# A change to a kernel

A Trainium2 kernel in raw Bass. Each change is traced through the code before it is run; then its result is given, and at the end why.

## The inputs

From the reference program:

~~~python
D_MODEL = 1024
BATCH = 1
SEQ = 512
DEPTH = 1
DEC_BATCH = 8
DEC_SEQ = 1
PAST_LEN = 4096
PAGE_SIZE = 128
D_A = D_MODEL
H_A = 8
DK_A = D_A // H_A
DV_A = D_A // H_A
D_B = D_MODEL
P_B = 64
H_B = D_B // P_B
N_STATE = 128
G_B = 2
CONV_W = 4
D_CONV_A = 2 * D_A
D_CONV_B = D_B + 2 * G_B * N_STATE
D_MIX = D_A + D_B
SPLIT_SIZES = (D_A, D_A, D_A, D_A, H_A, H_A, D_B, D_CONV_B, H_B)
D_PROJ = sum(SPLIT_SIZES)
CHUNK = 128
PEER_HEADS = 8
N_KEYS = 128
N_EXPERTS = N_KEYS * N_KEYS
D_KEY = 256
PEER_TOPK = 16
PEER_BLOCK = 256
EPS = 1e-6
kernel_name = 'hymba_mlstm_ssd_peer_step'
~~~

The reference program's inputs, by name, type and shape:

~~~text
x_prompt: float32 [1, 512, 1024]
x_sample: float32 [8, 1, 1024]
c_prompt: float32 [1, 1024]
c_sample: float32 [8, 1024]
state_mlstm_c: float32 [1, 8, 8, 128, 128]
state_mlstm_n: float32 [1, 8, 8, 128]
state_mlstm_m: float32 [1, 8, 8]
state_mlstm_conv: float32 [1, 8, 3, 2048]
state_ssm: float32 [1, 8, 16, 64, 128]
state_ssm_conv: float32 [1, 8, 3, 1536]
w_ada: float32 [1, 1024, 6144]
b_ada: float32 [1, 6144]
norm1_g: float32 [1, 1024]
norm2_g: float32 [1, 1024]
w_in: float32 [1, 1024, 6688]
mlstm_gate_b: float32 [1, 2, 8]
conv_a_w: float32 [1, 4, 2048]
conv_a_b: float32 [1, 2048]
mlstm_norm_g: float32 [1, 1024]
conv_b_w: float32 [1, 4, 1536]
conv_b_b: float32 [1, 1536]
dt_bias: float32 [1, 16]
a_log: float32 [1, 16]
d_skip: float32 [1, 16]
ssm_norm_g: float32 [1, 1024]
w_out: float32 [1, 2048, 1024]
peer_w_query: float32 [1, 1024, 2048]
peer_sub_keys: float32 [1, 2, 128, 128]
peer_u: float32 [1, 16384, 1024]
peer_v: float32 [1, 16384, 1024]
final_norm_g: float32 [1024]
~~~

## The kernel

This version passes the check below. Parts that the changes do not touch are left out, as marked.

~~~python
from contextlib import ExitStack
import concourse.bass as bass
from concourse import mybir
F32 = mybir.dt.float32
F32R = mybir.dt.float32r
BF16 = mybir.dt.bfloat16
U32 = mybir.dt.uint32
ALU = mybir.AluOpType
ACT = mybir.ActivationFunctionType
AX_X = mybir.AxisListType.X
P = 128
D = 1024
KD = D // P
T = 512
B = 8
N = T + B
HN = N // 2
L = 128
NC = T // L
H_A = 8
H_B = 16
# ... lines 22 to 24 left out
NQ, NK, NV, NO, NZ, NX = 0, 8, 16, 24, 32, 40
SLOTS = 52
IG0, Z0, DT0 = 4096, 4112, 6672
# ... lines 28 to 33 left out
KSCALE = float(P) ** -0.5
V_BADA, V_N1, V_N2, V_CAW = 0, 48, 56, 64
V_CAB, V_CBW, V_CBB, V_GA, V_GB, V_GF = 128, 144, 192, 204, 212, 220
NVEC = 228
class Chain:
    def __init__(self, engine, sem):
        self.engine, self.sem, self.n = engine, sem, 0
    def __call__(self, instruction):
        self.n += 1
        instruction.then_inc(self.sem, 1)
        self.engine.wait_ge(self.sem, self.n)
    def take(self, vector):
        pass
# ... lines 47 to 51 left out
    def sem(self, name):
        self.semaphores.append(self.nc.alloc_semaphore(name=name))
        return self.semaphores[-1]
# ... lines 55 to 58 left out
def halves(t):
    return t.rearrange("p (a n) -> p a n", a=2)
def setup_phase(nc, A, S):
# ... lines 62 to 67 stand in the diff
        zeroed, consts, turned, moved, moved_c = sem("zeroed"), sem("consts"), sem("turned"), sem("moved"), sem("moved_c")
        pool_own = sem("pool_own_set")
        loads = [
# ... lines 71 to 90 left out
        block = ctx.enter_context(nc.Block())
        @block.sync
        def _(sp):
            for tile, at, src in loads:
                sp.dma_start(rows[at:at + src.shape[0], tile, :], src).then_inc(rows_in, 16)
# ... lines 96 to 99 left out
            for at, col, n in ((0, IG0, 8), (32, IG0 + 8, 8), (64, DT0, 16)):
                sp.dma_start(S.wg[:, :, at:at + n], wi[:, :, col:col + n]).then_inc(small_in, 16)
            for row, src in enumerate((A["mlstm_gate_b"][0, 0], A["mlstm_gate_b"][0, 1])):
                sp.dma_start(S.col[0:H_A, row:row + 1], src.rearrange("(a b) -> a b", b=1)).then_inc(small_in, 16)
            for row, name in ((2, "dt_bias"), (3, "a_log"), (4, "d_skip")):
                sp.dma_start(S.col[0:H_B, row:row + 1], A[name][0].rearrange("(a b) -> a b", b=1)).then_inc(small_in, 16)
# ... lines 106 to 108 left out
        def _(pool):
            own = Chain(pool, pool_own)
            own(nc.gpsimd.memset(S.ident[:, :], 0.0))
            nc.gpsimd.affine_select(out=S.ident[:, :], in_=S.ident[:, :], compare_op=ALU.not_equal, fill=1.0,
# ... lines 113 to 115 left out
            own(nc.gpsimd.memset(S.far[:, :], 0.0))
            own(nc.gpsimd.affine_select(out=S.far[:, :], in_=S.far[:, :], compare_op=ALU.is_ge, fill=FAR,
                                        base=0, pattern=[[1, P]], channel_multiplier=-1))
# ... lines 119 to 124 stand in the diff
            nc.vector.tensor_copy(S.vec[:, P:NVEC], ps[0][:, P:P + 100])
            nc.vector.tensor_copy(S.xT[:, :, T:N].rearrange("p k b -> p b k"),
                                  ps[0][:, 384:448].rearrange("p (b k) -> p b k", k=KD))
            nc.vector.tensor_copy(S.n0[:, :], ps[0][:, 448:512]).then_inc(moved, 1)
            nc.vector.tensor_copy(S.cbufa[:, 0:384], ps[1][:, 0:384])
            nc.vector.tensor_copy(S.cbufb[:, 0:128], ps[1][:, 384:512])
            nc.vector.tensor_copy(S.cbufb[:, 128:288], ps[2][:, 0:160]).then_inc(moved, 1)
# ... lines 132 to 143 stand in the diff
            pe.wait_ge(rows_in, 16 * len(loads))
            for t in range(10):
                h = height[t]
                mm = nc.tensor.transpose(ps[t // 4][:, t % 4 * P:t % 4 * P + h], rows[0:h, t, :], S.ident[0:h, 0:h])
# ... lines 148 to 156 left out
def project(nc, name, runs, w, K, X, width, evict):
    cols = 4096 // K
    per = cols // P
    wv = w.rearrange("(k p) n -> p k n", p=P)
    with Phase(nc) as ctx:
        wb = [ctx.enter_context(nc.sbuf_tensor(f"wb{i}_{name}", [P, K, cols], F32)) for i in range(2)]
        ps = [ctx.enter_context(nc.psum_tensor(f"ps{i}_{name}", [P, 2, 512], F32)) for i in range(2)]
        w_in = [ctx.sem(f"w_in{i}_{name}") for i in range(2)]
        product = ctx.sem(f"product_{name}")
        evicted = ctx.sem(f"evicted_{name}")
        block = ctx.enter_context(nc.Block())
        def over_runs(engine, step):
            pairs = 0
            for col, n, chunk in runs:
                with engine.Fori(0, n) as i:
                    for j in range(2):
                        step(i, pairs, j, col, chunk)
                pairs += n
        @block.sync
        def _(sp):
            def load(i, pairs, j, col, _):
                sp.wait_ge(product, 2 * per * i + per * (2 * pairs + j + 1))
                sp.dma_start(wb[j][:, :, :], wv[:, :, bass.ds(i * (2 * cols) + (col + j * cols), cols)]).then_inc(w_in[j], 16)
            over_runs(sp, load)
        @block.tensor
        def _(pe):
            pe.sem_inc(product, 2 * per)
            def multiply(i, pairs, j, *_):
# ... lines 185 to 203 left out
def project_split(nc, name, runs, w, XH, XL, out):
    per = 2
    cols = per * P
    wv = w.rearrange("(k p) n -> p k n", p=P)
    with Phase(nc) as ctx:
        sb = lambda n, s, d=F32: ctx.enter_context(nc.sbuf_tensor(f"{n}_{name}", s, d))
        wb = [sb(f"wb{i}", [P, KD, cols]) for i in range(2)]
        wH = [sb(f"wH{i}", [P, KD, P], F32R) for i in range(2)]
        wL = [sb(f"wL{i}", [P, KD, P], F32R) for i in range(2)]
        ps = [ctx.enter_context(nc.psum_tensor(f"ps{i}_{name}", [P, 2, 512], F32)) for i in range(2)]
        w_in = [ctx.sem(f"w_in{i}_{name}") for i in range(2)]
        high, low, product, evicted = (ctx.sem(f"{n}_{name}") for n in ("high", "low", "product", "evicted"))
        block = ctx.enter_context(nc.Block())
        def over_runs(engine, step):
            pairs = 0
            for col, n, chunk in runs:
                with engine.Fori(0, n) as i:
                    for j in range(2):
                        step(i, pairs, j, col, chunk)
                pairs += n
        @block.sync
        def _(sp):
            def load(i, pairs, j, col, _):
                sp.wait_ge(low, 2 * per * i + per * (2 * pairs + j + 1))
                sp.dma_start(wb[j][:, :, :], wv[:, :, bass.ds(i * (2 * cols) + (col + j * cols), cols)]).then_inc(w_in[j], 16)
            over_runs(sp, load)
        @block.scalar
        def _(act):
            def move_high(i, pairs, j, *_):
                act.wait_ge(w_in[j], 16 * i + 16 * (pairs + 1))
                for m in range(per):
                    act.wait_ge(product, 2 * per * i + (2 * per * pairs + j * per + m + 1))
                    nc.scalar.activation(wH[m][:, :, :], wb[j][:, :, m * P:(m + 1) * P], ACT.Copy).then_inc(high, 1)
            over_runs(act, move_high)
        @block.gpsimd
        def _(pool):
            pool.sem_inc(low, 2 * per)
            def move_low(i, pairs, j, *_):
                for m in range(per):
                    pool.wait_ge(high, 2 * per * i + (2 * per * pairs + j * per + m + 1))
                    nc.gpsimd.tensor_tensor(wL[m][:, :, :], wb[j][:, :, m * P:(m + 1) * P], wH[m][:, :, :].bitcast(F32), ALU.subtract).then_inc(low, 1)
            over_runs(pool, move_low)
        @block.tensor
        def _(pe):
            pe.sem_inc(product, 2)
            def multiply(i, pairs, j, *_):
                for m in range(per):
                    c = 2 * per * pairs + j * per + m
                    pe.wait_ge(low, 2 * per * i + (c + 1 + 2 * per))
                    pe.wait_ge(evicted, 2 * per * i + (c + 1))
                    for h in range(2):
                        tok = slice(h * HN, (h + 1) * HN)
# ... lines 256 to 259 left out
                    mm.then_inc(product, 1)
            over_runs(pe, multiply)
        @block.vector
        def _(dve):
            dve.sem_inc(evicted, 2)
            def move(i, pairs, j, _, chunk):
                for m in range(per):
                    c = j * per + m
                    dve.wait_ge(product, 2 * per * i + (2 * per * pairs + c + 1 + 2))
# ... lines 269 to 320 stand in the diff
        ps = ctx.enter_context(nc.psum_tensor(f"ps_{name}", [P, 2, 512], F32))
        squared, summed, scaled, rooted = (ctx.sem(f"{n}_{name}") for n in ("squared", "summed", "scaled", "rooted"))
        act_own = ctx.sem(f"act_own_{name}")
        dve_own = ctx.sem(f"dve_own_{name}")
        block = ctx.enter_context(nc.Block())
        @block.scalar
        def _(act):
# ... lines 328 to 334 left out
            nc.scalar.activation(S.rb[:, :], S.rb[:, :], ACT.Exp, scale=-0.5).then_inc(rooted, 1)
        @block.tensor
        def _(pe):
            for k in range(n_chunks):
                pe.wait_ge(squared, k + 1)
                for h in range(2):
                    mm = nc.tensor.matmul(ps[:, h, 0:HN], S.ones[:, :], sq[:, k % 2, h * HN:(h + 1) * HN],
                                          start=(k == 0), stop=(k == n_chunks - 1))
                mm.then_inc(summed, 1)
        @block.vector
        def _(dve):
            dve.wait_ge(summed, n_chunks)
            nc.vector.tensor_scalar(halves(S.rb[:, :]), ps[:, :, 0:HN], 1.0 / (n_chunks * P), EPS, ALU.mult, ALU.add).then_inc(scaled, 1)
            dve.wait_ge(rooted, 1)
            finish(dve, Chain(dve, dve_own))
# ... lines 350 to 362 left out
def gates_phase(nc, A, S, R, O):
    with Phase(nc) as ctx:
        sem = ctx.sem
        sb = lambda n, s: ctx.enter_context(nc.sbuf_tensor(n, s, F32))
# ... lines 367 to 383 left out
        acted, zeroed, dve_own, act_own, pool_own = sem("acted"), sem("zeroed_gate"), sem("dve_own_gate"), sem("act_own_gate"), sem("pool_own_gate")
        rowed, columned, expanded, spread, out_done = sem("rowed"), sem("columned"), sem("expanded"), sem("spread"), sem("gate_out")
        block = ctx.enter_context(nc.Block())
        @block.gpsimd
        def _(pool):
            own = Chain(pool, pool_own)
            own(nc.gpsimd.memset(pick[:, :, :], 0.0))
            for at in (0, 32):
                own(nc.gpsimd.affine_select(out=pick[:, :, :], in_=pick[:, :, :], compare_op=ALU.not_equal, fill=1.0,
                                            base=-at, pattern=[[-1, H_B], [0, P]], channel_multiplier=1))
            own(nc.gpsimd.tensor_copy(S.pick[:, :, :], pick[:, :, :]))
# ... lines 395 to 427 left out
        def _(dve):
# ... lines 429 to 445 left out
            for c in range(NC):
                at = slice(c * L, (c + 1) * L)
# ... lines 448 to 450 left out
            for c in range(NC):
                at = slice(c * L, (c + 1) * L)
# ... lines 453 to 469 left out
            v.tensor_copy(S.mP[:, :], mc[:, NC:NC + 1]).then_inc(rowed, 2)
            dve.wait_ge(acted, 2)
            v.tensor_tensor(xa[:, :, :], bcast(va[:, :], 1, H_A), bcast(S.ident[0:H_A, 0:H_A], 2, 28), ALU.mult)
            v.tensor_tensor(xb[:, :, :], bcast(vb[:, :], 1, H_B), bcast(S.ident[0:H_B, 0:H_B], 2, 21), ALU.mult).then_inc(expanded, 1)
# ... lines 474 to 481 left out
            v.tensor_copy(S.bb[:, :, :].rearrange("p a b -> p (a b)"), pb[:, 1, 0:336]).then_inc(spread, 1)
        @block.sync
        def _(sp):
            sp.wait_ge(rowed, 2)
            sp.dma_start(O["p_m"][0, 0].rearrange("(h a) -> h a", a=1), S.mP[:, :]).then_inc(out_done, 16)
            sp.dma_start(O["s_m"][0].rearrange("b h -> h b"), S.mS[:, :], allow_slow_non_contiguous=True).then_inc(out_done, 16)
            sp.wait_ge(out_done, 32)
def conv_phase(nc, A, S, O):
    with Phase(nc) as ctx:
# ... lines 491 to 577 stand in the diff
            sp.wait_ge(out_done, 16 * 6)
def mlstm_phase(nc, S, R, O):
    with Phase(nc) as ctx:
        sem = ctx.sem
        sb = lambda n, s: ctx.enter_context(nc.sbuf_tensor(n, s, F32))
# ... lines 583 to 592 left out
        bank = lambda n: ctx.enter_context(nc.psum_tensor(n, [P, 512], F32))
# ... lines 594 to 597 left out
        ones_set, squared, centred, var_ready, rooted, normed, hturned, hmoved, dve_own, act_own, n_out, o_done = (
            sem(n + "_ml") for n in ("ones_set", "squared", "centred", "var_ready", "rooted", "normed", "hturned", "hmoved", "dve_own", "act_own", "n_out", "out_done"))
        block = ctx.enter_context(nc.Block())
        q, k, v = (lambda h, c, s=s: S.proj[:, s + h, c * L:(c + 1) * L] for s in (NQ, NK, NV))
        col = lambda c, quantity, h: S.cols[:, c, quantity, h:h + 1]
# ... lines 603 to 731 left out
        def _(sp):
            sp.wait_ge(c_ready, NC * H_A)
            sp.dma_start(O["p_c"][0, 0].rearrange("h d v -> d h v"), C[:, :, 0:P]).then_inc(o_done, 16)
            sp.wait_ge(n_out, 2)
            sp.dma_start(O["p_n"][0, 0], S.nrow[:, :]).then_inc(o_done, 16)
            sp.wait_ge(o_done, 32)
def ssd_phase(nc, S, R, O):
    with Phase(nc) as ctx:
        sem = ctx.sem
        sb = lambda n, s: ctx.enter_context(nc.sbuf_tensor(n, s, F32))
# ... lines 742 to 750 left out
        bank = lambda n: ctx.enter_context(nc.psum_tensor(n, [P, 512], F32))
        a, cb, py = ([bank(f"{n}{i}_ssd") for i in range(2)] for n in ("a", "cb", "py"))
# ... lines 753 to 756 left out
        block = ctx.enter_context(nc.Block())
        tok = lambda slot, c: S.proj[:, slot, c * L:(c + 1) * L]
        col = lambda c, quantity, h: S.cols[:, c, quantity, h:h + 1]
# ... lines 760 to 879 left out
        def _(sp):
            for g in range(G_B):
                sp.wait_ge(m["so_ready"], g + 1)
                sp.dma_start(O["p_ssm"][0, 0, HG * g:HG * (g + 1)].rearrange("(f a) p n -> (a p) f n", a=2), so[:, :, :]).then_inc(m["o_done"], 16)
            sp.wait_ge(m["o_done"], 16 * G_B)
# ... lines 885 to 888 left out
        sem = ctx.sem
        sb = lambda n, s: ctx.enter_context(nc.sbuf_tensor(n, s, F32))
# ... lines 891 to 898 left out
        nrow = sb("nrow_sm", [64, P])
# ... lines 900 to 905 left out
        block = ctx.enter_context(nc.Block())
# ... lines 907 to 993 left out
            V.tensor_tensor(brow[32:32 + B, :], ph[0:B, :], brow[0:B, :].bitcast(F32), ALU.subtract).then_inc(m["rows"], 1)
# ... lines 995 to 1074 left out
JG = 4
# ... lines 1076 to 1082 left out
        block = ctx.enter_context(nc.Block())
        @block.vector
        def _(dve):
            own = Chain(dve, own_s)
            for k in range(KD):
                nc.vector.scalar_tensor_tensor(out=S.xT[:, k, 0:T], in0=src[:, k, 0:T], scalar=S.mod[:, gate + k, 0:1],
                                               in1=S.xT[:, k, 0:T], op0=ALU.mult, op1=ALU.add)
            own(nc.vector.tensor_tensor(t[:, :, :], src[:, :, T:N], S.mod[:, gate:gate + KD, 1:9], ALU.mult))
            own(nc.vector.tensor_tensor(S.xT[:, :, T:N], S.xT[:, :, T:N], t[:, :, :], ALU.add))
def split_phase(nc, name, src, XH, XL, gates_of=None):
    S = gates_of
    with Phase(nc) as ctx:
        high, low, gated, moved = (ctx.sem(f"{n}_{name}") for n in ("high", "low", "gated", "moved"))
        ps = ctx.enter_context(nc.psum_tensor(f"ps_{name}", [P, 2, 512], F32))
        block = ctx.enter_context(nc.Block())
        @block.scalar
        def _(act):
            for k in range(KD):
                nc.scalar.activation(XH[:, k, :], src[:, k, :], ACT.Copy).then_inc(high, 1)
            if S:
                act.wait_ge(gated, 1)
                nc.scalar.activation(halves(S.gate[:, :]), ps[0:96, :, 0:HN], ACT.Copy).then_inc(moved, 1)
        @block.tensor
        def _(pe):
            if S:
                for h in range(2):
                    for k in range(KD):
                        mm = nc.tensor.matmul(ps[0:96, h, 0:HN], S.wg[:, k, :], src[:, k, h * HN:(h + 1) * HN],
                                              start=(k == 0), stop=(k == KD - 1))
                mm.then_inc(gated, 1)
        @block.vector
        def _(dve):
            for k in range(KD):
                dve.wait_ge(high, k + 1)
                nc.vector.tensor_tensor(XL[:, k, :], src[:, k, :], XH[:, k, :].bitcast(F32), ALU.subtract).then_inc(low, 1)
            dve.wait_ge(low, KD)
# ... lines 1119 to 1123 left out
        ps = [ctx.enter_context(nc.psum_tensor(f"ps_sc{i}", [P, 4, P], F32)) for i in range(4)]
        pk = ctx.enter_context(nc.psum_tensor("pk_sc", [P, 4, P], F32))
        keys_in, keys_t, keys_s, gathered, scored, kept = (ctx.sem(n + "_sc") for n in ("keys_in", "keys_t", "keys_s", "gathered", "scored", "kept"))
        block = ctx.enter_context(nc.Block())
        @block.sync
        def _(sp):
            sp.dma_start(keys[:, :, :], A["peer_sub_keys"][0].rearrange("j k d -> k j d")).then_inc(keys_in, 16)
            sp.wait_ge(keys_in, 16)
        @block.vector
        def _(dve):
            nc.vector.tensor_copy(qs[:, :, :, :].rearrange("p j h b -> p h j b"),
                                  qry[:, :, T:N].rearrange("p (h j) b -> p h j b", j=2)).then_inc(gathered, 1)
# ... lines 1136 to 1164 left out
    LINKS = 19
    def __init__(self, nc, S, name, ctx, rows, H, lists=None):
        sb = lambda n, s, d=F32: ctx.enter_context(nc.sbuf_tensor(f"{n}_{name}", s, d))
        self.nc, self.S, self.H, self.rows = nc, S, H, rows
        self.lists = lists if lists is not None else sb("lists", [rows, 2 * H, NKEY])
        self.top = sb("top", [rows, 2 * H, TOPK])
# ... lines 1171 to 1181 left out
        self.sum = sb("sum", [rows, H])
    def best_of(self, own, half, values, work, top, idx, n):
        V = self.nc.vector
        at = slice(8 * half, 8 * half + 8)
        src = work if half else values
# ... lines 1187 to 1201 left out
        V, n, H = self.nc.vector, self.rows, self.H
# ... lines 1203 to 1224 left out
        V = self.nc.vector
# ... lines 1226 to 1228 left out
        V = self.nc.vector
# ... lines 1230 to 1233 left out
        V = self.nc.vector
# ... lines 1235 to 1242 left out
        self.engine, self.sem, self.i, self.links, self.n = engine, sem, i, links, 0
# ... lines 1244 to 1253 left out
        sb = lambda n, s, d=F32: ctx.enter_context(nc.sbuf_tensor(f"{n}_{name}", s, d))
        self.nc, self.S, self.base, self.pairs, self.bufs, self.dram = nc, S, base, pairs, bufs, hidden_dram
# ... lines 1256 to 1265 left out
        self.turned, self.high, self.low, self.hidden, self.gelued = (ctx.sem(f"{n}_{name}") for n in ("turned", "high", "low", "hidden", "gelued"))
    def load(self, sp, i, p):
        b, per = p % self.bufs, self.pairs // self.bufs
        sp.wait_ge(self.turned, 4 * self.pairs * i + 4 * (p + 1))
        sp.dma_start(self.u[b][:, :, :], self.uv[:, bass.ds(i * (2 * self.pairs) + 2 * (self.base + p), 2), :]).then_inc(self.u_in[b], 16)
# ... lines 1271 to 1273 left out
        p, b, per = u // 2, u // 2 % self.bufs, self.pairs // self.bufs
# ... lines 1275 to 1282 left out
        S = self.S
# ... lines 1284 to 1293 left out
    def move_high(self, act, i, u):
        for x in range(2):
            act.wait_ge(self.turned, 2 * self.units * i + (2 * u + x + 1 + 4 * self.bufs))
            if x == 0:
                act.wait_ge(self.hidden, 2 * self.units * i + (2 * u + 2))
            self.nc.scalar.activation(self.utH[u % 2][:, 4 * x:4 * x + 4, :], self.pt[x][:, :, :], ACT.Copy).then_inc(self.high, 1)
    def gelu(self, act, i, u):
        b, per = u // 2 % self.bufs, self.pairs // self.bufs
# ... lines 1302 to 1320 left out
    def move_low(self, dve, i, u):
        for x in range(2):
            dve.wait_ge(self.high, 2 * self.units * i + (2 * u + x + 1))
            self.nc.vector.tensor_tensor(self.utL[u % 2][:, 4 * x:4 * x + 4, :], self.pt[x][:, :, :],
                                         self.utH[u % 2][:, 4 * x:4 * x + 4, :].bitcast(F32), ALU.subtract).then_inc(self.low, 1)
def topk_phase(nc, A, S, hidden_dram):
    with Phase(nc) as ctx:
        H = Hidden(nc, A, S, "tk", ctx, 0, PAIRS_TK, 3, hidden_dram)
        K = TopK(nc, S, "tk", ctx, P, PH)
# ... lines 1330 to 1337 left out
        block = ctx.enter_context(nc.Block())
        U = H.units
# ... lines 1340 to 1452 left out
def gate_matrix_phase(nc, A, S, gates, hidden_dram):
    QUADS = (0, 1, 2, 2, 2, 2, 2, 2)
# ... lines 1455 to 1457 left out
    with Phase(nc) as ctx:
        H = Hidden(nc, A, S, "gm", ctx, NC * PAIRS_TK, PAIRS_GM, 2, hidden_dram)
        sb = lambda n, s: ctx.enter_context(nc.sbuf_tensor(n, s, F32))
# ... lines 1461 to 1463 left out
        ps = [ctx.enter_context(nc.psum_tensor(f"ps_gm{i}", [P, 4, P], F32)) for i in range(BANKS)]
        picks, hot, multiplied, staged, stored = (ctx.sem(n + "_gm") for n in ("picks", "hot", "multiplied", "staged", "stored"))
        block = ctx.enter_context(nc.Block())
        gv = gates.rearrange("g i b e -> i b g e")
        U = H.units
        first = [sum(QUADS[:u]) for u in range(U + 1)]
        @block.sync
        def _(sp):
            with sp.Fori(0, NTB) as i:
                for p in range(PAIRS_GM):
                    H.load(sp, i, p)
# ... lines 1475 to 1541 left out
def value_phase(nc, A, S, gates, hidden_dram):
    with Phase(nc) as ctx:
        sem = ctx.sem
        sb = lambda n, s, d=F32: ctx.enter_context(nc.sbuf_tensor(n, s, d))
# ... lines 1546 to 1550 left out
        wH = [sb(f"wH{i}", [P, JG, N], F32R) for i in range(2)]
        wL = [sb(f"wL{i}", [P, JG, N], F32R) for i in range(2)]
        po = [ctx.enter_context(nc.psum_tensor(f"po_v{i}", [P, 2, 512], F32)) for i in range(4)]
        v_in, a_in, g_in = ([sem(f"{n}_in{i}_v") for i in range(2)] for n in "vag")
        high, low, weighted, w_high, w_low, mixed, added, zero = (
            sem(n + "_v") for n in ("high", "low", "weighted", "w_high", "w_low", "mixed", "added", "zero"))
        block = ctx.enter_context(nc.Block())
# ... lines 1558 to 1620 left out
        def _(pe):
            pe.sem_inc(mixed, 2 * KD)
            with pe.Fori(0, NG // 2) as i:
                for s in range(2):
                    for kp in range(KD // 2):
                        pe.wait_ge(added, 2 * KD * i + (KD * s + 2 * kp + 2 + KD))
                        for j in range(JG):
# ... lines 1628 to 1630 left out
                            for x in range(2):
                                k = 2 * kp + x
                                cols = slice(k * P, (k + 1) * P)
                                for h in range(2):
                                    tok = slice(h * HN, (h + 1) * HN)
# ... lines 1636 to 1640 left out
def output_phase(nc, S, O, y):
    with Phase(nc) as ctx:
        st = [ctx.enter_context(nc.sbuf_tensor(f"st_out{i}", [P, 2, 512], F32)) for i in range(2)]
        ps = [ctx.enter_context(nc.psum_tensor(f"ps_out{i}", [P, 2, 512], F32)) for i in range(2)]
        turned, moved, done = (ctx.sem(n + "_out") for n in ("turned", "moved", "done"))
        block = ctx.enter_context(nc.Block())
# ... lines 1647 to 1656 left out
        def _(act):
            for t, (_, n, _) in enumerate(tiles):
                act.wait_ge(turned, t + 1)
                if t >= 2:
                    act.wait_ge(done, 16 * (t - 1))
                nc.scalar.activation(st[t % 2][0:n], ps[t % 2][0:n], ACT.Copy).then_inc(moved, 1)
        @block.sync
        def _(sp):
            for t, (_, n, dst) in enumerate(tiles):
                sp.wait_ge(moved, t + 1)
                sp.dma_start(dst, st[t % 2][0:n].rearrange("p a b -> p (a b)")).then_inc(done, 16)
                sp.wait_ge(done, 16 * (t + 1))
class Buffers:
    pass
def program(nc, A, O, gates, hidden_dram):
    S, R = Buffers(), Buffers()
    with ExitStack() as whole:
        def sb(ctx, name, shape, dt=F32):
            t = ctx.enter_context(nc.sbuf_tensor(name, shape, dt))
            return t
        S.ident = sb(whole, "ident", [P, P])
        S.ones = sb(whole, "ones", [P, P])
        S.iota = sb(whole, "iota", [P, P])
        S.vec = sb(whole, "vec", [P, NVEC])
        S.mod = sb(whole, "mod", [P, 48, 9])
        S.rb = sb(whole, "rb", [P, N])
        S.gs = sb(whole, "gs", [P, KD, 9])
        S.xT = sb(whole, "xT", [P, KD, N])
        with ExitStack() as mixers:
            S.far = sb(mixers, "far", [P, P])
            S.wg = sb(mixers, "wg", [P, KD, 96])
# ... lines 1688 to 1694 stand in the diff
            S.ea = sb(mixers, "ea", [H_B, 1])
            S.mS = sb(mixers, "mS", [H_A, B])
            S.mP = sb(mixers, "mP", [H_A, 1])
            S.cols = sb(mixers, "cols", [P, NC, 8, H_B])
            S.ba = sb(mixers, "ba", [P, H_A, 28])
            S.bb = sb(mixers, "bb", [P, H_B, 21])
            S.nrow = sb(mixers, "nrow", [H_A, P])
            setup_phase(nc, A, S)
            modulation_phase(nc, A, S)
            S.proj = sb(mixers, "proj", [P, SLOTS, N])
            with ExitStack() as ctx:
                hT = S.proj[:, SLOTS - KD:SLOTS, :]
                hH = sb(ctx, "hH_in", [P, KD, N], F32R)
# ... lines 1708 to 1714 stand in the diff
            R.dt = sb(mixers, "row_dt", [H_B, N])
            R.split_M = sb(mixers, "split_M", [SPLIT, T], F32R)
            R.split_cum = sb(mixers, "split_cum", [SPLIT, T], F32R)
            S.pick = sb(mixers, "pick", [SPLIT, H_B, P], F32R)
            gates_phase(nc, A, S, R, O)
            conv_phase(nc, A, S, O)
            mlstm_phase(nc, S, R, O)
            ssd_phase(nc, S, R, O)
            sample_phase(nc, A, S, O)
            def gain(dve, own):
                for k in range(KD):
                    last = nc.vector.scalar_tensor_tensor(out=S.proj[:, NZ + k, :], in0=S.proj[:, NZ + k, :], scalar=S.vec[:, V_GB + k:V_GB + k + 1],
                                                          in1=S.rb[:, :], op0=ALU.mult, op1=ALU.mult)
                own(last)
            norm_phase(nc, "ssm", S, lambda k: S.proj[:, NZ + k, :], KD, gain)
            mixed = lambda c, bank: nc.scalar.activation(S.proj[:, bass.ds(c + NK, 1), :].rearrange("p c (a n) -> p (c a) n", a=2), bank[:, :, 0:HN], ACT.Copy)
# ... lines 1731 to 1734 left out
            S.hH = sb(experts, "hH", [P, KD, N], F32R)
            S.hL = sb(experts, "hL", [P, KD, N], F32R)
# ... lines 1737 to 1767 left out
def kernel(**inputs):
# ... lines 1769 to 1773 left out
    arrays, ins, outs = {}, {}, {}
# ... lines 1775 to 1778 left out
    for i, (name, shape) in enumerate(_OUTS):
        outs[name] = nc.dram_tensor(f"out_{i}_dram", shape, F32, kind="ExternalOutput").ap()
# ... lines 1781 to 1785 left out
~~~

## The check

Each version is built for the chip and then run in the instruction-level simulator with its race detector on. The run must end, and the outputs must be finite and agree with the reference within bounds. A version can fail by a data race, a semaphore race, a deadlock, NaN or inf, wrong values, a read of memory that it has not written, or a refusal by the build. The simulator fills memory that was never written with NaN and refuses most reads of bytes that still belong to an earlier tile.

## Change 1, to the kernel above

~~~diff
--- before.py
+++ after.py
@@ -62,6 +62,7 @@
     with Phase(nc) as ctx:
         sem = ctx.sem
         rows = ctx.enter_context(nc.sbuf_tensor("rows", [P, 11, P], F32))
+        sil = ctx.enter_context(nc.sbuf_tensor("sil", [P, KD, 10], F32))
         xrow = ctx.enter_context(nc.sbuf_tensor("xrow", [P, NC, D], F32))
         ps = [ctx.enter_context(nc.psum_tensor(f"ps_set{i}", [P, 512], F32)) for i in range(8)]
         rows_in, x_in, small_in = sem("rows_in"), sem("x_in"), sem("small_in")
@@ -119,6 +120,7 @@
         @block.vector
         def _(dve):
             nc.vector.memset(S.wg[:, :, :], 0.0).then_inc(zeroed, 1)
+            nc.vector.memset(sil[:, :, :], 0.0)
             nc.vector.memset(S.ones[:, :], 1.0)
             dve.wait_ge(turned, 3)
             nc.vector.tensor_copy(S.vec[:, 0:P], ps[0][:, 0:P])
@@ -132,12 +134,16 @@
             for k in range(KD):
                 dve.wait_ge(turned, 4 + k)
                 nc.vector.tensor_copy(S.xT[:, k, 0:T], ps[3 + k % 5][:, :]).then_inc(moved, 1)
+            dve.wait_ge(moved_c, 2)
+            nc.vector.tensor_tensor(S.silc[:, :, 10:20], sil[:, :, :], S.silc[:, :, 0:10].bitcast(F32), ALU.subtract)
         @block.scalar
         def _(act):
             act.wait_ge(moved, 1)
-            nc.scalar.activation(S.silc[:, :, 0:1], ps[0][:, 256:264].rearrange("p (k a) -> p k a", a=1), ACT.Silu)
-            nc.scalar.activation(S.silc[:, :, 1:9].rearrange("p k b -> p b k"),
+            nc.scalar.activation(sil[:, :, 0:1], ps[0][:, 256:264].rearrange("p (k a) -> p k a", a=1), ACT.Silu)
+            nc.scalar.activation(sil[:, :, 1:9].rearrange("p k b -> p b k"),
                                  ps[0][:, 264:328].rearrange("p (b k) -> p b k", k=KD), ACT.Silu).then_inc(moved_c, 1)
+            act.wait_ge(moved_c, 1)
+            nc.scalar.activation(S.silc[:, :, 0:10], sil[:, :, :], ACT.Copy).then_inc(moved_c, 1)
         @block.tensor
         def _(pe):
             pe.wait_ge(consts, 1)
@@ -269,52 +275,189 @@
                     nc.vector.tensor_copy(out[:, bass.ds(2 * per * i + (chunk + c), 1), :].rearrange("p c (a n) -> p (c a) n", a=2),
                                           ps[m][:, :, 0:HN]).then_inc(evicted, 1)
             over_runs(dve, move)
+def input_phase(nc, A, S, XH, XL):
+    per = 2
+    cols = per * P
+    wv = A["w_in"][0].rearrange("(k p) n -> p k n", p=P)
+    conv_b, conv_a = (16, V_CBW, 12, V_CBB), (0, V_CAW, 16, V_CAB)
+    runs = [(Z0 + D, 3, NX, conv_b), (0, 4, NQ, conv_a), (2 * D, 2, NV, None), (3 * D, 2, NO, ACT.Sigmoid), (Z0, 2, NZ, ACT.Silu)]
+    with Phase(nc) as ctx:
+        sb = lambda n, s, d=F32: ctx.enter_context(nc.sbuf_tensor(f"{n}_in", s, d))
+        wb = [sb(f"wb{i}", [P, KD, cols]) for i in range(2)]
+        wH = [sb(f"wH{i}", [P, KD, P], F32R) for i in range(2)]
+        wL = [sb(f"wL{i}", [P, KD, P], F32R) for i in range(2)]
+        y = sb("y", [P, 2, T])
+        ps = [ctx.enter_context(nc.psum_tensor(f"ps{i}_in", [P, 2, 512], F32)) for i in range(2)]
+        w_in = [ctx.sem(f"w_in{i}_in") for i in range(2)]
+        high, low, product, evicted, own, convd, used = (ctx.sem(f"{n}_in") for n in ("high", "low", "product", "evicted", "dve_own", "convd", "used"))
+        block = ctx.enter_context(nc.Block())
+        slot = lambda i, first: S.proj[:, bass.ds(2 * per * i + first, 1), :]
+        split = lambda t: t.rearrange("p c (a n) -> p (c a) n", a=2)
+        def over_runs(engine, step, peel=False):
+            chunks = 0
+            for r, run in enumerate(runs):
+                n = run[1] - (peel and r == len(runs) - 1)
+                with engine.Fori(0, n) as i:
+                    for c in range(2 * per):
+                        step(i, chunks + c, c, run, False)
+                chunks += 2 * per * run[1]
+            if peel:
+                for c in range(2 * per):
+                    step(run[1] - 1, chunks - 2 * per * run[1] + c, c, run, c == 2 * per - 1)
+        @block.sync
+        def _(sp):
+            def load(i, n, c, run, _):
+                if c % per == 0:
+                    sp.wait_ge(low, 2 * per * i + (n + per))
+                    sp.dma_start(wb[c // per][:, :, :], wv[:, :, bass.ds(i * (2 * cols) + (run[0] + c * P), cols)]).then_inc(w_in[c // per], 16)
+            over_runs(sp, load)
+        @block.scalar
+        def _(act):
+            def move_high(i, n, c):
+                j = c // per % 2
+                if c % per == 0:
+                    act.wait_ge(w_in[j], 16 * i + 16 * (n // (2 * per) + 1))
+                act.wait_ge(product, 2 * per * i + (n + 1))
+                nc.scalar.activation(wH[c % per][:, :, :], wb[j][:, :, c % per * P:(c % per + 1) * P], ACT.Copy).then_inc(high, 1)
+            def step(i, n, c, run, last):
+                if not last:
+                    move_high(i, n + 1, c + 1)
+                _, _, first, then = run
+                if isinstance(then, tuple):
+                    act.wait_ge(convd, 2 * per * i + (n + 1))
+                    nc.scalar.activation(slot(i, first + c)[:, :, 0:T], y[:, c % 2:c % 2 + 1, :], ACT.Silu).then_inc(used, 1)
+                elif then is not None:
+                    act.wait_ge(product, 2 * per * i + (n + 1 + 2))
+                    nc.scalar.activation(split(slot(i, first + c)), ps[c % per][:, :, 0:HN], then).then_inc(evicted, 1)
+            act.sem_inc(used, 2)
+            act.wait_ge(product, 1)
+            move_high(0, 0, 0)
+            over_runs(act, step, peel=True)
+        @block.gpsimd
+        def _(pool):
+            pool.sem_inc(low, 2 * per)
+            def move_low(i, n, c, *_):
+                pool.wait_ge(high, 2 * per * i + (n + 1))
+                nc.gpsimd.tensor_tensor(wL[c % per][:, :, :], wb[c // per][:, :, c % per * P:(c % per + 1) * P], wH[c % per][:, :, :].bitcast(F32),
+                                        ALU.subtract).then_inc(low, 1)
+            over_runs(pool, move_low)
+        @block.tensor
+        def _(pe):
+            pe.sem_inc(product, 2)
+            def multiply(i, n, c, *_):
+                pe.wait_ge(low, 2 * per * i + (n + 1 + 2 * per))
+                pe.wait_ge(evicted, 2 * per * i + (n + 1))
+                for h in range(2):
+                    tok = slice(h * HN, (h + 1) * HN)
+                    for k in range(KD):
+                        for p, (a, b) in enumerate(((wH, XH), (wH, XL), (wL, XH))):
+                            mm = nc.tensor.matmul(ps[c % per][:, h, 0:HN], a[c % per][:, k, :], b[:, k, tok],
+                                                  start=(k == 0 and p == 0), stop=(k == KD - 1 and p == 2))
+                mm.then_inc(product, 1)
+            over_runs(pe, multiply)
+        @block.vector
+        def _(dve):
+            V = nc.vector
+            dve.sem_inc(evicted, 2)
+            LINKS = 4
+            def step(i, n, c, run, _):
+                _, _, first, then = run
+                if then is not None and not isinstance(then, tuple):
+                    return
+                x = slot(i, first + c)
+                dve.wait_ge(product, 2 * per * i + (n + 1 + 2))
+                V.tensor_copy(split(x), ps[c % per][:, :, 0:HN]).then_inc(evicted, 1)
+                if then is None:
+                    return
+                raw, taps, stride, bias = then
+                col = lambda at: S.vec[:, bass.ds(2 * per * i + (at + c), 1)]
+                yc = y[:, c % 2:c % 2 + 1, :]
+                link = lambda k: dve.wait_ge(own, 2 * per * LINKS * i + (LINKS * n + k))
+                dve.wait_ge(evicted, 2 * per * i + (n + 1 + 2))
+                dve.wait_ge(used, 2 * per * i + (n + 1))
+                V.tensor_scalar(yc, x[:, :, 0:T], col(taps + 3 * stride), col(bias), ALU.mult, ALU.add).then_inc(own, 1)
+                V.tensor_copy(S.raw[:, bass.ds(2 * per * i + (raw + c), 1), :], x[:, :, T - 3:N]).then_inc(own, 1)
+                link(2)
+                for j in (2, 1, 0):
+                    d = 3 - j
+                    tap = V.scalar_tensor_tensor(out=yc[:, :, d:T], in0=x[:, :, 0:T - d], scalar=col(taps + j * stride),
+                                                 in1=yc[:, :, d:T], op0=ALU.mult, op1=ALU.add)
+                    if j:
+                        tap.then_inc(own, 1)
+                        link(2 + d)
+                    else:
+                        tap.then_inc(convd, 1)
+            over_runs(dve, step)
 def bcast(ap, dim, n):
     return ap.unsqueeze(dim).to_broadcast(ap.shape[:dim] + (n,) + ap.shape[dim:])
 class Modulation:
-    COLS = 2
+    WIDE = 20
+    PER = 16
     def __init__(self, nc, A, S, name, ctx, first, n):
-        self.nc, self.S, self.first, self.n, self.blocks = nc, S, first, n, n // self.COLS
-        self.w = [ctx.enter_context(nc.sbuf_tensor(f"w{i}_{name}", [P, KD, self.COLS * P], F32)) for i in range(2)]
-        self.bank = ctx.enter_context(nc.psum_tensor(f"bank_{name}", [P, 512], F32))
+        self.nc, self.S, self.first, self.n, self.banks = nc, S, first, n, n // self.PER
+        sb = lambda n, d=F32: [ctx.enter_context(nc.sbuf_tensor(f"{n}{i}_{name}", [P, KD, P], d)) for i in range(2)]
+        self.w, self.high_w, self.low_w = sb("w"), sb("wH", F32R), sb("wL", F32R)
+        self.bank = [ctx.enter_context(nc.psum_tensor(f"bank{i}_{name}", [P, 512], F32)) for i in range(self.banks)]
+        self.sum = ctx.enter_context(nc.sbuf_tensor(f"sum_{name}", [P, self.PER, 9], F32))
         self.w_in = [ctx.sem(f"w_in{i}_{name}") for i in range(2)]
-        self.product, self.modded = ctx.sem(f"product_{name}"), ctx.sem(f"modded_{name}")
+        self.high, self.low, self.product, self.modded = (ctx.sem(f"{n}_{name}") for n in ("high", "low", "product", "modded"))
         self.view = A["w_ada"][0].rearrange("(k p) n -> p k n", p=P)
     def load(self, sp):
-        cols = self.COLS * P
-        with sp.Fori(0, self.blocks // 2) as i:
+        with sp.Fori(0, self.n // 2) as i:
             for j in range(2):
-                sp.wait_ge(self.product, 2 * i + (j + 1))
-                sp.dma_start(self.w[j][:, :, :], self.view[:, :, bass.ds(i * (2 * cols) + (self.first * P + j * cols), cols)]).then_inc(self.w_in[j], 16)
+                sp.wait_ge(self.low, 2 * i + (j + 1))
+                sp.dma_start(self.w[j][:, :, :], self.view[:, :, bass.ds(i * (2 * P) + (self.first + j) * P, P)]).then_inc(self.w_in[j], 16)
+    def move_high(self, act):
+        act.sem_inc(self.product, 2)
+        with act.Fori(0, self.n // 2) as i:
+            for j in range(2):
+                act.wait_ge(self.w_in[j], 16 * i + 16)
+                act.wait_ge(self.product, 2 * i + (j + 1))
+                self.nc.scalar.activation(self.high_w[j][:, :, :], self.w[j][:, :, :], ACT.Copy).then_inc(self.high, 1)
+    def move_low(self, queue, engine):
+        queue.sem_inc(self.low, 2)
+        with queue.Fori(0, self.n // 2) as i:
+            for j in range(2):
+                queue.wait_ge(self.high, 2 * i + (j + 1))
+                engine.tensor_tensor(self.low_w[j][:, :, :], self.w[j][:, :, :], self.high_w[j][:, :, :].bitcast(F32), ALU.subtract).then_inc(self.low, 1)
     def multiply(self, pe):
-        pe.sem_inc(self.product, 2)
-        with pe.Fori(0, self.blocks // 2) as i:
-            for j in range(2):
-                pe.wait_ge(self.w_in[j], 16 * i + 16)
-                for m in range(self.COLS):
+        for bank in range(self.banks):
+            with pe.Fori(0, self.PER // 2) as i:
+                for j in range(2):
+                    pe.wait_ge(self.low, 2 * i + (bank * self.PER + j + 3))
+                    at = i * (2 * self.WIDE) + j * self.WIDE
                     for k in range(KD):
-                        mm = self.nc.tensor.matmul(self.bank[:, bass.ds(i * (2 * self.COLS * 9) + (j * self.COLS + m) * 9, 9)],
-                                                   self.w[j][:, k, m * P:(m + 1) * P], self.S.silc[:, k, :], start=(k == 0), stop=(k == KD - 1))
-                mm.then_inc(self.product, 1)
-    def keep(self, dve):
-        at = slice(self.first, self.first + self.n)
-        dve.wait_ge(self.product, self.blocks + 2)
-        self.nc.vector.tensor_tensor(self.S.mod[:, at, :], self.bank[:, 0:9 * self.n].rearrange("p (c s) -> p c s", s=9),
-                                     bcast(self.S.vec[:, V_BADA + self.first:V_BADA + self.first + self.n], 2, 9), ALU.add).then_inc(self.modded, 1)
-        dve.wait_ge(self.modded, 1)
+                        self.nc.tensor.matmul(self.bank[bank][:, bass.ds(at, self.WIDE)], self.high_w[j][:, k, :],
+                                              self.S.silc[:, k, :], start=(k == 0), stop=False)
+                        mm = self.nc.tensor.matmul(self.bank[bank][:, bass.ds(at, self.WIDE // 2)], self.low_w[j][:, k, :],
+                                                   self.S.silc[:, k, 0:self.WIDE // 2], start=False, stop=(k == KD - 1))
+                    mm.then_inc(self.product, 1)
+    def keep(self, dve, own):
+        V = self.nc.vector
+        dve.wait_ge(self.product, self.n + 2)
+        for bank in range(self.banks):
+            c0 = self.first + bank * self.PER
+            parts = self.bank[bank][:, 0:self.WIDE * self.PER].rearrange("p (c s) -> p c s", s=self.WIDE)
+            own(V.tensor_tensor(self.sum[:, :, :], parts[:, :, 0:9], bcast(self.S.vec[:, V_BADA + c0:V_BADA + c0 + self.PER], 2, 9), ALU.add))
+            own(V.tensor_tensor(self.S.mod[:, c0:c0 + self.PER, :], self.sum[:, :, :], parts[:, :, 10:19], ALU.add))
 def modulation_phase(nc, A, S):
     with Phase(nc) as ctx:
         M = Modulation(nc, A, S, "ada", ctx, 0, 16)
+        dve_own = ctx.sem("dve_own_ada")
         block = ctx.enter_context(nc.Block())
         @block.sync
         def _(sp):
             M.load(sp)
+        @block.scalar
+        def _(act):
+            M.move_high(act)
         @block.tensor
         def _(pe):
             M.multiply(pe)
         @block.vector
         def _(dve):
-            M.keep(dve)
+            M.move_low(dve, nc.vector)
+            M.keep(dve, Chain(dve, dve_own))
 def norm_phase(nc, name, S, X, n_chunks, finish):
     with Phase(nc) as ctx:
         sq = ctx.enter_context(nc.sbuf_tensor(f"sq_{name}", [P, 2, N], F32))
@@ -491,87 +634,57 @@
         M = Modulation(nc, A, S, "ada2", ctx, 16, 32)
         sem = ctx.sem
         sb = lambda n, s: ctx.enter_context(nc.sbuf_tensor(n, s, F32))
-        y = sb("y_conv", [P, 4, T])
         ys = sb("ys_conv", [P, 28, B])
         ts = sb("ts_conv", [P, 28, B])
-        raw = sb("raw_conv", [P, 28, 3 + B])
         tail = sb("tail_conv", [32, 28 * P])
-        ps = [ctx.enter_context(nc.psum_tensor(f"ps_conv{i}", [P, 512], F32)) for i in range(7)]
-        first, convd, used, dve_own, act_own = sem("first_tap"), sem("convd"), sem("silu_done"), sem("dve_own_conv"), sem("act_own_conv")
-        kept, tailed, rowed, out_done = sem("raw_kept"), sem("tail_turned"), sem("tail_moved"), sem("conv_out")
-        samples = sem("samples_convd")
+        ps = [ctx.enter_context(nc.psum_tensor(f"ps_conv{i}", [P, 512], F32)) for i in range(6)]
+        dve_own, tailed, rowed, out_done, samples = (sem(n) for n in ("dve_own_conv", "tail_turned", "tail_moved", "conv_out", "samples_convd"))
         block = ctx.enter_context(nc.Block())
-        slot = lambda i: i if i < 16 else NX + i - 16
-        def tap(i, j):
-            return S.vec[:, V_CAW + 16 * j + i:V_CAW + 16 * j + i + 1] if i < 16 else S.vec[:, V_CBW + 12 * j + i - 16:V_CBW + 12 * j + i - 15]
-        def bias(i):
-            return S.vec[:, V_CAB + i:V_CAB + i + 1] if i < 16 else S.vec[:, V_CBB + i - 16:V_CBB + i - 15]
+        @block.gpsimd
+        def _(pool):
+            M.move_low(pool, nc.gpsimd)
         @block.scalar
         def _(act):
-            for i in range(28 + 2):
-                if i < 28:
-                    if i >= 4:
-                        act.wait_ge(used, i - 3)
-                    nc.scalar.activation(y[:, i % 4, :], S.proj[:, slot(i), 0:T], ACT.Identity, bias=bias(i), scale=tap(i, 3)).then_inc(first, 1)
-                if i >= 2:
-                    act.wait_ge(convd, i - 1)
-                    nc.scalar.activation(S.proj[:, slot(i - 2), 0:T], y[:, (i - 2) % 4, :], ACT.Silu).then_inc(used, 1)
+            M.move_high(act)
             act.wait_ge(samples, 1)
             nc.scalar.activation(S.proj[:, 0:16, T:N], ys[:, 0:16, :], ACT.Silu)
-            nc.scalar.activation(S.proj[:, NX:NX + 12, T:N], ys[:, 16:28, :], ACT.Silu)
-            for k in range(KD):
-                nc.scalar.activation(S.proj[:, NZ + k, :], S.proj[:, NZ + k, :], ACT.Silu)
-            for k in range(KD):
-                last = nc.scalar.activation(S.proj[:, NO + k, :], S.proj[:, NO + k, :], ACT.Sigmoid)
-            last.then_inc(used, 1)
+            nc.scalar.activation(S.proj[:, NX:NX + 12, T:N], ys[:, 16:28, :], ACT.Silu).then_inc(samples, 1)
         @block.vector
         def _(dve):
             own = Chain(dve, dve_own)
             v = nc.vector
-            v.tensor_copy(raw[:, 0:16, :], S.proj[:, 0:16, T - 3:N])
-            v.tensor_copy(raw[:, 16:28, :], S.proj[:, NX:NX + 12, T - 3:N]).then_inc(kept, 1)
-            dve.wait_ge(kept, 1)
             for lo, n, w, b, buf in ((0, 16, V_CAW, V_CAB, S.cbufa), (16, 12, V_CBW, V_CBB, S.cbufb)):
                 o = ys[:, lo:lo + n, :]
                 t = ts[:, lo:lo + n, :]
                 bv = buf[:, :].rearrange("p (b j r) -> p j r b", b=B, j=3)
-                own(v.tensor_tensor(o, raw[:, lo:lo + n, 3:11], bcast(S.vec[:, w + 3 * n:w + 4 * n], 2, B), ALU.mult))
+                own(v.tensor_tensor(o, S.raw[:, lo:lo + n, 3:11], bcast(S.vec[:, w + 3 * n:w + 4 * n], 2, B), ALU.mult))
                 own(v.tensor_tensor(o, o, bcast(S.vec[:, b:b + n], 2, B), ALU.add))
                 for j in range(3):
                     own(v.tensor_tensor(t, bv[:, j], bcast(S.vec[:, w + j * n:w + (j + 1) * n], 2, B), ALU.mult))
                     own(v.tensor_tensor(o, o, t, ALU.add))
             dve.sem_inc(samples, 1)
-            for i in range(28):
-                dve.wait_ge(first, i + 1)
-                for j in (2, 1, 0):
-                    d = 3 - j
-                    ins = v.scalar_tensor_tensor(out=y[:, i % 4, d:T], in0=S.proj[:, slot(i), 0:T - d], scalar=tap(i, j),
-                                                 in1=y[:, i % 4, d:T], op0=ALU.mult, op1=ALU.add)
-                    if j:
-                        own(ins)
-                    else:
-                        ins.then_inc(convd, 1)
-            dve.wait_ge(used, 29)
-            v.tensor_scalar(S.proj[:, NK:NK + 8, :], S.proj[:, NK:NK + 8, :], KSCALE, None, ALU.mult).then_inc(rowed, 1)
             for i in range(7):
                 dve.wait_ge(tailed, i + 1)
-                v.tensor_copy(tail[0:11, i * 512:(i + 1) * 512], ps[i][0:11, :]).then_inc(rowed, 1)
-            M.keep(dve)
+                v.tensor_copy(tail[0:11, i * 512:(i + 1) * 512], ps[i % 6][0:11, :]).then_inc(rowed, 1)
+            v.tensor_scalar(S.proj[:, NK:NK + 8, 0:T], S.proj[:, NK:NK + 8, 0:T], KSCALE, None, ALU.mult)
+            dve.wait_ge(samples, 2)
+            v.tensor_scalar(S.proj[:, NK:NK + 8, T:N], S.proj[:, NK:NK + 8, T:N], KSCALE, None, ALU.mult)
+            M.keep(dve, own)
         @block.tensor
         def _(pe):
-            pe.wait_ge(kept, 1)
             for i in range(28):
-                mm = nc.tensor.transpose(ps[i // 4][0:11, i % 4 * P:i % 4 * P + P], raw[:, i, :], S.ident[:, :])
+                if i == 24:
+                    pe.wait_ge(rowed, 1)
+                mm = nc.tensor.transpose(ps[i // 4 % 6][0:11, i % 4 * P:i % 4 * P + P], S.raw[:, i, :], S.ident[:, :])
                 if i % 4 == 3:
                     mm.then_inc(tailed, 1)
             M.multiply(pe)
         @block.sync
         def _(sp):
-            n = 0
-            for key, src, cols, at in (("conva", A["state_mlstm_conv"], 2048, 0), ("convb", A["state_ssm_conv"], 1536, 2048)):
+            for key, src in (("conva", A["state_mlstm_conv"]), ("convb", A["state_ssm_conv"])):
                 sp.dma_start(O["s_" + key][0, :, 0:2, :], src[0, :, 1:3, :]).then_inc(out_done, 16)
             M.load(sp)
-            sp.wait_ge(rowed, 8)
+            sp.wait_ge(rowed, 7)
             for key, cols, at in (("conva", 2048, 0), ("convb", 1536, 2048)):
                 sp.dma_start(O["p_" + key][0, 0], tail[0:3, at:at + cols]).then_inc(out_done, 16)
                 sp.dma_start(O["s_" + key][0, :, 2, :], tail[3:11, at:at + cols]).then_inc(out_done, 16)
@@ -1688,7 +1801,8 @@
             S.col = sb(mixers, "col", [H_B, 5])
             S.gate = sb(mixers, "gate", [96, N])
             S.m0T = sb(mixers, "m0T", [H_A, B])
-            S.silc = sb(mixers, "silc", [P, KD, 9])
+            S.silc = sb(mixers, "silc", [P, KD, 20], F32R)
+            S.raw = sb(mixers, "raw", [P, 28, 3 + B])
             S.n0 = sb(mixers, "n0", [P, 64])
             S.cbufa = sb(mixers, "cbufa", [P, 384])
             S.cbufb = sb(mixers, "cbufb", [P, 288])
@@ -1708,7 +1822,7 @@
                 hL = sb(ctx, "hL_in", [P, KD, N], F32R)
                 norm_phase(nc, "n1", S, lambda k: S.xT[:, k, :], KD, modulate(nc, S, hT, V_N1, 0, 8))
                 split_phase(nc, "split1", hT, hH, hL, gates_of=S)
-                project_split(nc, "in", [(0, 8, 0), (Z0, 5, NZ)], A["w_in"][0], hH, hL, S.proj)
+                input_phase(nc, A, S, hH, hL)
             R.a = sb(mixers, "row_a", [H_A, N])
             R.M = sb(mixers, "row_M", [H_A, N])
             R.cum = sb(mixers, "row_cum", [H_B, N])
~~~

### Trace

1. Hunks in diff order.
- Setup buffers: adds `sil` [P, 8, 10].
- Setup DVE: memset of `sil`, then a closing subtract into `S.silc[:, :, 10:20]`, gated by `moved_c` 2.
- Setup ACT: both Silu write `sil`; a Copy into F32R `S.silc[:, :, 0:10]` follows, and `moved_c` now reaches 2.
- `input_phase`: new. Buffers `wb`, `wH`, `wL`, `y`, `ps`; semaphores `w_in`, `high`, `low`, `product`, `evicted`, `own`, `convd`, `used`; 52 chunks.
- `Modulation`: high/low split, 20 PSUM columns per chunk, 16 chunks per bank. `modulation_phase` gains an ACT stream.
- `conv_phase`: long convolution removed, `S.raw` read, `ps_conv` 7 to 6 banks, Pool stream added.
- `program`: `S.silc` becomes [P, 8, 20] F32R, `S.raw` is added, `input_phase` is called.

2. Setup. Does ACT write `sil` before its memset lands? The memset precedes the copies that end in `.then_inc(moved, 1)` on the DVE queue. ACT then waits `moved` 1. The Copy follows `act.wait_ge(moved_c, 1)`, and DVE subtracts after `moved_c` 2. Column 9 is the memset zero, so `silc` columns 9 and 19 are finite.

3. Modulation counts, chunk m. `low` starts at 2 and `load` waits m+1, so the third load waits 3, after chunk 0's subtract has read `w[0]`. `high_w` reuse waits `product` m+1 with start 2, which is chunk m-2. PE waits `low` at 2i + 16*bank + j + 3 = m+3, its own chunk. `keep` waits 18 or 34. `act.sem_inc(self.product, 2)` precedes every `high`, hence every `low` and PE increment, so ACT and PE are ordered there.

4. Modulation bank. Sixteen groups of 20 columns use 320 of 512. Each group finishes before the next `start=True`, which clears bits and keeps data. Low products add on columns 0:10, whose bits were just set. Columns 10:20 end on a matmul with `stop=False`; the last-matmul flag has no hardware effect by the PSUM page. Each `keep` instruction has one PSUM input.

5. Conv phase. Banks: 2 plus 6 = 8. Transposes 24 to 27 return to `ps[0]` after `pe.wait_ge(rowed, 1)`, which is the copy of its first contents. `rowed` ends at 7, the sync wait. `samples` goes 1 by DVE, then 2 by ACT after its wait. K's sample columns are scaled after `samples` 2, and `out_done` totals 6 DMAs. The removed `used` 29 and `kept` leave with their consumers.

6. `input_phase` loads. Chunk n = 0 waits `low` 2 and n = 2 waits 4; both pass on the initial 4. Chunk 4 waits 6, after chunks 0 and 1 have been subtracted from `wb[0]`. Middle trip: run conv_a, i = 1, c = 2 has n = 14, m = 18, wait 20, meaning chunks 0 to 15 are done with `wb[1]`. The columns are `c * P` = 0 and 256 plus 512i. The last i = 1 in Z gives m = 48 and 50.

7. ACT look-ahead. `move_high(i, n + 1, c + 1)` at c = 3 has j = 4 // 2 % 2 = 0. With n = 3 it waits 16i + 32, the next load of `wb[0]`. The `product` wait is m+1, so chunk m-2 has left `wH`. The peel runs Z's i = 0 in the loop, then i = 1 with n = 52 - 8 + c, so m = 48 to 51; only 51 skips the look-ahead. Is there a circular wait? At step m ACT issues high m+1, needing product of m-1, then waits for DVE's chunk m, whose high was issued a step earlier. The stream advances.

8. Convolution. `own` per chunk: tensor_scalar, raw copy, tap 2, tap 1 = 4 = `LINKS`. The links are at 2, 3 and 4. `convd` m+1 counts because chunks 0 to 27 are all convolved; `used` starts at 2 and protects `y[c % 2]`. The raw copy is ahead of `link(2)`, which covers it, before ACT overwrites `x[:, :, 0:T]`. Raw indices 16 to 27 and 0 to 15 cover all 28. DVE's wait on `evicted` m+3 is its own eviction.

9. `evicted`: who increments it? DVE starts it at 2 and evicts runs X, QK and V, chunks 0 to 35. For O and Z, DVE returns and ACT issues `...HN], then).then_inc(evicted, 1)`, chunks 36 to 51. PE waits `pe.wait_ge(evicted, 2 * per * i + (n + 1))`, that is m+1.
At chunk 36 PE needs 37 = 2 + 35, so chunk 34 is evicted. At chunk 37 it needs 38 = 2 + 36, intended to mean that DVE has emptied chunk 35 from `ps[1]`.
Is ACT's chunk 36 increment held until DVE's chunk 35 is done? ACT waits `product` 38 for its look-ahead and 39 for its eviction. The first says chunk 35 is multiplied; the second says chunk 36 is multiplied. PE's chunk 36 depended only on eviction 34. V has no `convd`, and ACT takes no other signal from DVE there.
So DVE eviction 35 (`ps[1]`) and ACT eviction 36 (`ps[0]`) are unordered. With 35 evictions counted the value is 37; either increment makes 38 and releases chunk 37 into `ps[1]`. If ACT's arrives first, PE overwrites what DVE still reads. Usually DVE has finished during chunk 36's 48 matmuls, but only timing says so.

10. Does another place close this? ACT's own wait for chunk 37 is on `product`. `low` and `high` pass between ACT, Pool and PE, with no DVE. The initial `dve.sem_inc(evicted, 2)` precedes all of it. Nothing closes it.

11. Space in `input_phase`, bytes per partition. Whole: 512*3 + 912 + 1728 + 2080 + 288 + 16640 = 23184. Mixers before `proj`: 512 + 3072 + 20 + 2080 + 32 + 640 + 1232 + 256 + 1536 + 1152 + 4 + 32 + 4 + 2048 + 896 + 1344 + 512 = 15372. `proj` 108160, `hH` and `hL` 33280, phase 16384 + 8192 + 8192 + 4096 = 36864. The total is 216860. That exceeds 208 KiB (212992) by 3868 and lies under 224 KiB (229376). The Trainium skill's SBUF page puts usable space at about 208 KiB with the 16 KiB descriptor scratch reserved. Whether this build reserves all of it depends on the lines that construct the builder, which are left out. A refusal is a real second possibility.

12. Weighing. The count on `evicted` at the DVE-to-ACT handover is a fault in the printed lines on every schedule: PE's wait for 38 can be met by either engine's increment. The space total would come earlier, but only if the full scratch is reserved. Setup, Modulation, the convolution links and the conv phase close. The forecast is a semaphore race on `evicted` at chunk 37.

Verdict before the run: it fails with a semaphore race (chance of passing: 20 in 100).

### Result

The version was refused by the build.

~~~text
AssertionError: ran out of SBUF while allocating tensor wL1_in (dt.float32r[128, 8, 128]); need 4096B, have 4064B (base=225280, top=229344)
  line 1897, in kernel: program(nc, ins, outs, gates, hidden)
  line 1825, in program: input_phase(nc, A, S, hH, hL)
  line 288, in input_phase: wL = [sb(f"wL{i}", [P, KD, P], F32R) for i in range(2)]
  line 285, in <lambda>: sb = lambda n, s, d=F32: ctx.enter_context(nc.sbuf_tensor(f"{n}_in", s, d))
~~~

## Trying a fix

Step 11 found the shortage: `wL1_in` needs 4096B and has 4064B, from 225280 to 229344; `y_in` needs 4096 more, so 4128 are missing. Allocating `S.cols`, `S.ba`, `S.bb` after `input_phase` frees 4288. Step 9's separate `evicted` fault gets one ACT wait.

~~~diff
--- before.py
+++ after.py
@@ -329,4 +329,5 @@
                 elif then is not None:
                     act.wait_ge(product, 2 * per * i + (n + 1 + 2))
+                    act.wait_ge(evicted, 2 * per * i + (n + 2))
                     nc.scalar.activation(split(slot(i, first + c)), ps[c % per][:, :, 0:HN], then).then_inc(evicted, 1)
             act.sem_inc(used, 2)
@@ -1810,7 +1811,4 @@
             S.mS = sb(mixers, "mS", [H_A, B])
             S.mP = sb(mixers, "mP", [H_A, 1])
-            S.cols = sb(mixers, "cols", [P, NC, 8, H_B])
-            S.ba = sb(mixers, "ba", [P, H_A, 28])
-            S.bb = sb(mixers, "bb", [P, H_B, 21])
             S.nrow = sb(mixers, "nrow", [H_A, P])
             setup_phase(nc, A, S)
@@ -1824,4 +1822,7 @@
                 split_phase(nc, "split1", hT, hH, hL, gates_of=S)
                 input_phase(nc, A, S, hH, hL)
+            S.cols = sb(mixers, "cols", [P, NC, 8, H_B])
+            S.ba = sb(mixers, "ba", [P, H_A, 28])
+            S.bb = sb(mixers, "bb", [P, H_B, 21])
             R.a = sb(mixers, "row_a", [H_A, N])
             R.M = sb(mixers, "row_M", [H_A, N])
~~~

`wL1_in` then ends at 225088 and `y_in` at 229184, 160 bytes below the top. The moved tensors are likely first written in `gates_phase`; a left-out earlier use would break the build. At chunk 36 ACT waits for 38, so its increment follows DVE's for chunk 35, which needs only `product` 38: no circular wait. Later phases keep the 1584 bytes that `S.raw` and `S.silc` add, so one of them may still overflow. Chance of passing: 77 in 100.

The patched version was refused by the build.

~~~text
AssertionError: ran out of SBUF while allocating tensor junk_sm (dt.float32[128, 8, 128]); need 4096B, have 3904B (base=225440, top=229344)
  line 1898, in kernel: program(nc, ins, outs, gates, hidden)
  line 1838, in program: sample_phase(nc, A, S, O)
  line 1011, in sample_phase: junk = sb("junk_sm", [P, KD, P])
  line 1004, in <lambda>: sb = lambda n, s: ctx.enter_context(nc.sbuf_tensor(n, s, F32))
~~~

### A second try, on top of the first

The first fault is gone: `input_phase` now allocates, and the shortage it hid shows in `sample_phase`. `junk_sm` needs 4096B and has 3904B, from 225440 to 229344: 192 are missing, before `nrow_sm` takes 512 more. Moving `S.cols` changed no total there. The change did: `S.raw` adds 28 * 11 * 4 = 1232 bytes and `S.silc` grows from 288 to 640, together 1584, and both live until `mixers` closes. The unchanged kernel fitted, so giving back what these two add cures every later phase of `mixers` whose own buffers did not grow. `S.wg`, 3072 bytes, is last read by the matmuls of `split_phase` in the printed lines. `S.cols`, 4 * 8 * 16 * 4 = 2048 bytes, is likely first written in `gates_phase`, so it can lie in those bytes. `S.silc` cannot: it is already live while `S.wg` is.

~~~diff
--- before.py
+++ after.py
@@ -1822,5 +1822,5 @@
                 split_phase(nc, "split1", hT, hH, hL, gates_of=S)
                 input_phase(nc, A, S, hH, hL)
-            S.cols = sb(mixers, "cols", [P, NC, 8, H_B])
+            S.cols = S.wg[:, :, :].rearrange("p k n -> p (k n)")[:, 0:NC * 8 * H_B].rearrange("p (c q h) -> p c q h", c=NC, q=8)
             S.ba = sb(mixers, "ba", [P, H_A, 28])
             S.bb = sb(mixers, "bb", [P, H_B, 21])
~~~

`junk_sm` would start at 223392 and end at 227488, and what follows it has 448 bytes more than in the unchanged kernel. `input_phase` keeps its layout, since `S.cols` was not allocated there. The phase boundary likely orders the last read of `S.wg` before the first write of `S.cols`. The risks are a left-out later use of `S.wg`, an indexing that the view refuses, and values or races that no run has yet reached. Chance of passing: 77 in 100.

The patched version passed the check.

The run confirms that SBUF now suffices in every phase and that values and order pass the check; it was not run on a chip. The patch cures the fault and keeps the change. The tries guessed that no left-out line uses `S.cols`, `S.ba` or `S.bb` before `gates_phase`, or `S.wg` after it starts; the pass bears that out. What is given up is `S.wg` as separate storage. No run tested the `evicted` wait alone.

## Why change 1 failed

The rule that decides the case is the SBUF page's: of 224 KiB per partition, about 208 KiB remain beside the 16 KiB descriptor scratch. The message's addresses agree with it: step 11's tensors before `wL1` add up to 208668, and the other 16612 bytes fit that scratch plus 228, of which rounding is a likely part.

Before the change, `project_split` fitted beside the same `S.proj`, `hH` and `hL`. The change put 5680 bytes on top of that: 1232 for `S.raw`, 352 for `S.silc` and 4096 for `y`. With an overrun of 4128, about 1552 bytes had been spare.

The second refusal follows the same rule by lifetime. `y` goes with its phase, but `S.raw` and `S.silc` stay in `mixers`, so 1584 bytes also load phases that the change never edits. `sample_phase` had less than that to spare. Delaying an allocation helps the phases before it and leaves later ones as full; sharing bytes with a dead tensor relieves both.

On a chip. The build refuses this version, so no program exists and nothing reaches a chip.

The trace in hindsight. Step 11 added the tensors correctly to 216860 and found them 3868 bytes over 212992, yet left the limit open: "Whether this build reserves all of it depends on the lines that construct the builder". The SBUF page states the 16 KiB carveout, and the refusal agrees with it. The 3868 is 260 short of the real overrun, 4128; rounding, which it did not count, is a likely part. The step also summed `input_phase` alone, so it missed that the lasting growth would overflow `sample_phase`.

Step 12 then ranked the possible race first, although an overflow stops the build before anything runs. "on every schedule" there applies to the missing order, not to a bad outcome.

The race of step 9 holds in the printed code. ACT's increment for chunk 36 is not counted by the order PE intends at 38, and it comes neither after PE's wait nor after DVE's increment for chunk 35. The patched version does not have it: `act.wait_ge(evicted, 2 * per * i + (n + 2))` makes ACT wait for 38 before it evicts chunk 36. No run shows whether the detector would have reported it.

To carry over. When a change adds or enlarges SBUF tensors, add up every live tensor against the usable space of about 208 KiB, at each phase inside the lifetime of what was added, and rank an overflow above any race, since the build meets it first.
